# Early reuse of the x2 tiles by ring slot 9, and moving the last x2 and root stores to the sync queue

A Trainium2 kernel in raw Bass, reviewed for correctness before it was run.

## The reference

~~~python
import math
import jax, jax.numpy as jnp
from jax import lax
import numpy as np
D_MODEL = 1024
BATCH = 1
SEQ = 512
DEPTH = 1
DEC_BATCH = 8
DEC_SEQ = 1
PAST_LEN = 4096
PAGE_SIZE = 128
D_MIX = D_MODEL
D_SSM = D_MIX // 2
D_GMLP = D_MIX - D_SSM
SSM_GROUP = 16
N_SSM_GROUPS = D_SSM // SSM_GROUP
SSM_STATE = 64
CHUNK = 128
N_GMLP_HEADS = 4
GMLP_HEAD = D_GMLP // N_GMLP_HEADS
N_EXPERT_GROUPS = 4
EXPERTS_PER_GROUP = 8
N_EXPERTS = N_EXPERT_GROUPS * EXPERTS_PER_GROUP
TOP_K_INNER = 2
D_EXPERT = D_MODEL // 2
D_IN = 2 * D_SSM + 2 * D_GMLP
EPS = 1e-6
DT_MIN = 1e-3
DT_MAX = 1e-1
kernel_name = 'hymba_s5_gmlp_hmoe_step'
def _rmsnorm(x, g):
    xf = x.astype(jnp.float32)
    y = xf * lax.rsqrt(jnp.mean(xf * xf, axis=-1, keepdims=True) + EPS) * g.astype(jnp.float32)
    return y.astype(x.dtype)
def _cplx_affine_combine(e1, e2):
    a1r, a1i, b1r, b1i = e1
    a2r, a2i, b2r, b2i = e2
    ar = a2r * a1r - a2i * a1i
    ai = a2r * a1i + a2i * a1r
    br = a2r * b1r - a2i * b1i + b2r
    bi = a2r * b1i + a2i * b1r + b2i
    return (ar, ai, br, bi)
def _ssm(xa, h0_re, h0_im, lam_re, lam_im, log_dt, b_re, b_im, c_re, c_im, d_skip):
    f32 = jnp.float32
    lam_re = lam_re.astype(f32)
    lam_im = lam_im.astype(f32)
    dt = jnp.exp(log_dt.astype(f32))[:, None]
    mag = jnp.exp(lam_re * dt)
    ang = lam_im * dt
    lb_re = mag * jnp.cos(ang)
    lb_im = mag * jnp.sin(ang)
    den = lam_re * lam_re + lam_im * lam_im
    nr = lb_re - 1.0
    ni = lb_im
    k_re = (nr * lam_re + ni * lam_im) / den
    k_im = (ni * lam_re - nr * lam_im) / den
    b_re = b_re.astype(f32)
    b_im = b_im.astype(f32)
    bb_re = k_re[:, :, None] * b_re - k_im[:, :, None] * b_im
    bb_im = k_re[:, :, None] * b_im + k_im[:, :, None] * b_re
    bu_re = jnp.einsum('nlgh,gph->nlgp', xa, bb_re)
    bu_im = jnp.einsum('nlgh,gph->nlgp', xa, bb_im)
    h0_re = h0_re.astype(f32)
    h0_im = h0_im.astype(f32)
    bu_re = bu_re.at[:, 0].add(lb_re * h0_re - lb_im * h0_im)
    bu_im = bu_im.at[:, 0].add(lb_re * h0_im + lb_im * h0_re)
    a_re = jnp.broadcast_to(lb_re, bu_re.shape)
    a_im = jnp.broadcast_to(lb_im, bu_im.shape)
    _, _, h_re, h_im = lax.associative_scan(_cplx_affine_combine, (a_re, a_im, bu_re, bu_im), axis=1)
    y = (jnp.einsum('nlgp,ghp->nlgh', h_re, c_re.astype(f32))
         - jnp.einsum('nlgp,ghp->nlgh', h_im, c_im.astype(f32))
         + d_skip.astype(f32) * xa)
    return y, h_re[:, -1], h_im[:, -1]
def _spatial_gate(v, w_s, b_s):
    n, l = v.shape[0], v.shape[1]
    n_chunks = -(-l // CHUNK)
    pad = n_chunks * CHUNK - l
    vp = jnp.pad(v, ((0, 0), (0, pad), (0, 0), (0, 0)))
    vp = vp.reshape(n, n_chunks, CHUNK, N_GMLP_HEADS, GMLP_HEAD)
    mask = jnp.tril(jnp.ones((CHUNK, CHUNK), dtype=bool))
    w = jnp.where(mask[None], w_s, jnp.zeros_like(w_s)).astype(v.dtype)
    s = jnp.einsum('hij,ncjhd->ncihd', w, vp) + jnp.transpose(b_s).astype(v.dtype)[None, None, :, :, None]
    return s.reshape(n, n_chunks * CHUNK, N_GMLP_HEADS, GMLP_HEAD)[:, :l]
def _moe(h, p):
    f32 = jnp.float32
    n, l, d = h.shape
    t = h.reshape(n * l, d)
    gl = (t @ p['w_router_group']).astype(f32) + p['b_router_group'].astype(f32)
    pg = jax.nn.softmax(gl, axis=-1)
    gi = jnp.argmax(gl, axis=-1)
    p_top = jnp.take_along_axis(pg, gi[:, None], axis=1)
    el = ((t @ p['w_router_expert']).astype(f32) + p['b_router_expert'].astype(f32))
    el = el.reshape(-1, N_EXPERT_GROUPS, EXPERTS_PER_GROUP)
    el_sel = jnp.take_along_axis(el, gi[:, None, None], axis=1)[:, 0]
    pe = jax.nn.softmax(el_sel, axis=-1)
    wv, wi = lax.top_k(pe, TOP_K_INNER)
    wv = wv / jnp.sum(wv, axis=-1, keepdims=True) * p_top
    eidx = gi[:, None] * EXPERTS_PER_GROUP + wi
    combine = jnp.einsum('tk,tke->te', wv, jax.nn.one_hot(eidx, N_EXPERTS, dtype=f32)).astype(t.dtype)
    out = jnp.zeros_like(t)
    for e in range(N_EXPERTS):
        a = t @ p['w_gate'][e]
        u = t @ p['w_up'][e]
        out = out + combine[:, e:e + 1] * ((jax.nn.silu(a) * u) @ p['w_down'][e])
    return out.reshape(n, l, d)
def _layer(x, h0_re, h0_im, p):
    n, l = x.shape[0], x.shape[1]
    dt = x.dtype
    hn = _rmsnorm(x, p['norm1_g'])
    z = hn @ p['w_in']
    xa, ga, ub, vb = jnp.split(z, [D_SSM, 2 * D_SSM, 2 * D_SSM + D_GMLP], axis=-1)
    xa_f = xa.astype(jnp.float32).reshape(n, l, N_SSM_GROUPS, SSM_GROUP)
    y_a, h_re, h_im = _ssm(xa_f, h0_re, h0_im, p['lam_re'], p['lam_im'], p['log_dt'],
                           p['ssm_b_re'], p['ssm_b_im'], p['ssm_c_re'], p['ssm_c_im'], p['ssm_d'])
    y_a = (jax.nn.gelu(y_a.reshape(n, l, D_SSM), approximate=False)
           * jax.nn.sigmoid(ga.astype(jnp.float32))).astype(dt)
    ub = jax.nn.gelu(ub, approximate=False)
    vb = jax.nn.gelu(vb, approximate=False).reshape(n, l, N_GMLP_HEADS, GMLP_HEAD)
    vb = _rmsnorm(vb, p['gmlp_norm_g'])
    s = _spatial_gate(vb, p['gmlp_w_s'], p['gmlp_b_s'])
    y_b = ub * s.reshape(n, l, D_GMLP)
    mix = jnp.concatenate([_rmsnorm(y_a, p['out_norm_ssm_g']), _rmsnorm(y_b, p['out_norm_gmlp_g'])], axis=-1)
    x = x + mix @ p['w_out']
    x = x + _moe(_rmsnorm(x, p['norm2_g']), p)
    return x, h_re, h_im, vb.reshape(n, l, D_GMLP)
def setup_inputs(seed: int = 0) -> dict:
    key = jax.random.key(seed)
    ks = jax.random.split(key, 32)
    f32 = jnp.float32
    nrm = lambda k, shape, scale: jax.random.normal(k, shape, f32) * scale
    n_idx = jnp.arange(SSM_STATE, dtype=f32)
    inp = {}
    inp['x_prompt'] = nrm(ks[0], (BATCH, SEQ, D_MODEL), 1.0)
    inp['x_sample'] = nrm(ks[1], (DEC_BATCH, DEC_SEQ, D_MODEL), 1.0)
    inp['state_ssm_re'] = nrm(ks[2], (DEPTH, DEC_BATCH, N_SSM_GROUPS, SSM_STATE), 0.5)
    inp['state_ssm_im'] = nrm(ks[3], (DEPTH, DEC_BATCH, N_SSM_GROUPS, SSM_STATE), 0.5)
    inp['norm1_g'] = 1.0 + nrm(ks[4], (DEPTH, D_MODEL), 0.01)
    inp['w_in'] = nrm(ks[5], (DEPTH, D_MODEL, D_IN), D_MODEL ** -0.5)
    inp['lam_re'] = -0.5 + nrm(ks[6], (DEPTH, N_SSM_GROUPS, SSM_STATE), 0.01)
    inp['lam_im'] = math.pi * n_idx + nrm(ks[7], (DEPTH, N_SSM_GROUPS, SSM_STATE), 0.01)
    inp['log_dt'] = jax.random.uniform(ks[8], (DEPTH, N_SSM_GROUPS), f32, math.log(DT_MIN), math.log(DT_MAX))
    inp['ssm_b_re'] = nrm(ks[9], (DEPTH, N_SSM_GROUPS, SSM_STATE, SSM_GROUP), (2 * SSM_GROUP) ** -0.5)
    inp['ssm_b_im'] = nrm(ks[10], (DEPTH, N_SSM_GROUPS, SSM_STATE, SSM_GROUP), (2 * SSM_GROUP) ** -0.5)
    inp['ssm_c_re'] = nrm(ks[11], (DEPTH, N_SSM_GROUPS, SSM_GROUP, SSM_STATE), (2 * SSM_STATE) ** -0.5)
    inp['ssm_c_im'] = nrm(ks[12], (DEPTH, N_SSM_GROUPS, SSM_GROUP, SSM_STATE), (2 * SSM_STATE) ** -0.5)
    inp['ssm_d'] = nrm(ks[13], (DEPTH, N_SSM_GROUPS, SSM_GROUP), 1.0)
    inp['gmlp_norm_g'] = 1.0 + nrm(ks[14], (DEPTH, N_GMLP_HEADS, GMLP_HEAD), 0.01)
    inp['gmlp_w_s'] = nrm(ks[15], (DEPTH, N_GMLP_HEADS, CHUNK, CHUNK), CHUNK ** -0.5)
    inp['gmlp_b_s'] = 1.0 + nrm(ks[16], (DEPTH, N_GMLP_HEADS, CHUNK), 0.1)
    inp['out_norm_ssm_g'] = 1.0 + nrm(ks[17], (DEPTH, D_SSM), 0.01)
    inp['out_norm_gmlp_g'] = 1.0 + nrm(ks[18], (DEPTH, D_GMLP), 0.01)
    inp['w_out'] = nrm(ks[19], (DEPTH, D_MIX, D_MODEL), D_MIX ** -0.5)
    inp['norm2_g'] = 1.0 + nrm(ks[20], (DEPTH, D_MODEL), 0.01)
    inp['w_router_group'] = nrm(ks[21], (DEPTH, D_MODEL, N_EXPERT_GROUPS), D_MODEL ** -0.5)
    inp['b_router_group'] = nrm(ks[22], (DEPTH, N_EXPERT_GROUPS), 0.01)
    inp['w_router_expert'] = nrm(ks[23], (DEPTH, D_MODEL, N_EXPERTS), D_MODEL ** -0.5)
    inp['b_router_expert'] = nrm(ks[24], (DEPTH, N_EXPERTS), 0.01)
    inp['w_gate'] = nrm(ks[25], (DEPTH, N_EXPERTS, D_MODEL, D_EXPERT), D_MODEL ** -0.5)
    inp['w_up'] = nrm(ks[26], (DEPTH, N_EXPERTS, D_MODEL, D_EXPERT), D_MODEL ** -0.5)
    inp['w_down'] = nrm(ks[27], (DEPTH, N_EXPERTS, D_EXPERT, D_MODEL), D_EXPERT ** -0.5)
    inp['final_norm_g'] = 1.0 + nrm(ks[28], (D_MODEL,), 0.01)
    return inp
def reference(x_prompt, x_sample, state_ssm_re, state_ssm_im, norm1_g, w_in, lam_re, lam_im, log_dt,
              ssm_b_re, ssm_b_im, ssm_c_re, ssm_c_im, ssm_d, gmlp_norm_g, gmlp_w_s, gmlp_b_s,
              out_norm_ssm_g, out_norm_gmlp_g, w_out, norm2_g, w_router_group, b_router_group,
              w_router_expert, b_router_expert, w_gate, w_up, w_down, final_norm_g):
    sdt = state_ssm_re.dtype
    xp = x_prompt
    xs = x_sample
    re_p, im_p, re_s, im_s, v_s = [], [], [], [], []
    zeros_state = jnp.zeros((x_prompt.shape[0], N_SSM_GROUPS, SSM_STATE), jnp.float32)
    for i in range(DEPTH):
        p = dict(norm1_g=norm1_g[i], w_in=w_in[i], lam_re=lam_re[i], lam_im=lam_im[i], log_dt=log_dt[i],
                 ssm_b_re=ssm_b_re[i], ssm_b_im=ssm_b_im[i], ssm_c_re=ssm_c_re[i], ssm_c_im=ssm_c_im[i],
                 ssm_d=ssm_d[i], gmlp_norm_g=gmlp_norm_g[i], gmlp_w_s=gmlp_w_s[i], gmlp_b_s=gmlp_b_s[i],
                 out_norm_ssm_g=out_norm_ssm_g[i], out_norm_gmlp_g=out_norm_gmlp_g[i], w_out=w_out[i],
                 norm2_g=norm2_g[i], w_router_group=w_router_group[i], b_router_group=b_router_group[i],
                 w_router_expert=w_router_expert[i], b_router_expert=b_router_expert[i],
                 w_gate=w_gate[i], w_up=w_up[i], w_down=w_down[i])
        xp, hr_p, hi_p, _ = _layer(xp, zeros_state, zeros_state, p)
        xs, hr_s, hi_s, vrows = _layer(xs, state_ssm_re[i], state_ssm_im[i], p)
        re_p.append(hr_p.astype(sdt))
        im_p.append(hi_p.astype(sdt))
        re_s.append(hr_s.astype(sdt))
        im_s.append(hi_s.astype(sdt))
        v_s.append(vrows)
    y_prompt = _rmsnorm(xp, final_norm_g)
    y_sample = _rmsnorm(xs, final_norm_g)
    return (y_prompt, y_sample, jnp.stack(re_p), jnp.stack(im_p), jnp.stack(re_s), jnp.stack(im_s), jnp.stack(v_s))
_drawn_inputs = setup_inputs
def setup_inputs(seed=0):
    import zlib
    import numpy as np
    out = dict(_drawn_inputs(seed))
    spreads = {}
    factors = {'norm1_g': 4.18,
     'lam_re': 4.241,
     'gmlp_norm_g': 5.839,
     'out_norm_ssm_g': 6.797,
     'out_norm_gmlp_g': 6.647,
     'norm2_g': 3.692,
     'b_router_group': 4.774,
     'b_router_expert': 5.1,
     'final_norm_g': 5.466}
    for name, (base, spread) in spreads.items():
        noise = np.random.default_rng([zlib.crc32(name.encode()), seed]).standard_normal(out[name].shape)
        drawn = base * np.exp(spread * noise) if base else spread * noise
        out[name] = __import__('jax').numpy.asarray(drawn.astype(out[name].dtype))
    for name, factor in factors.items():
        out[name] = (out[name] * factor).astype(out[name].dtype)
    return out
~~~

## The kernel before

This version passed the check below.

Parts that the change does not touch are left out, as marked.

~~~python
import itertools
import math
from contextlib import ExitStack
import concourse.bass as bass
from concourse import mybir
D = 1024
DS = 512
NP_, NS = 512, 8
NTOK = NP_ + NS
NT = 5
ROWS = [128, 128, 128, 128, NS]
KD = D // 128
NQ, NST = 16, 128
T = 4
NB = NP_ // T
UC = NB + 2 * NS
YC = NB + NS
HC = YC + 1
HALF = NTOK // 2
NH = 4
NG, EPG, NE = 4, 8, 32
DE = 512
C = 64
NX = 2 * NTOK // C
NSLOT, UNIT = 10, 4096
FRONT_SLOTS = 6
ARENA = FRONT_SLOTS * UNIT
EPS = 1e-6
EMPTY = 2048
ROW = DE + 4
TWO_PI = 2.0 * math.pi
TWO_PI_IN, PI_IN = 6.283185, 3.1415925
MAGIC = 12582912.0
# ... lines 34 to 36 left out
BIG = 1e38
def build(nc, a, o):
    f32, i32, bf16 = mybir.dt.float32, mybir.dt.int32, mybir.dt.bfloat16
    ALU, ACT, AX = mybir.AluOpType, mybir.ActivationFunctionType, mybir.AxisListType
    ctx = ExitStack()
    with ctx:
        def sb(name, shape, dt=f32):
            return ctx.enter_context(nc.sbuf_tensor(name, shape, dt))
        def sem(name):
            return ctx.enter_context(nc.semaphore(name))
        x2_d = nc.dram_tensor("x2_d", (2 * NTOK, ROW), f32, kind="Internal").ap()
        y2_d = nc.dram_tensor("y2_d", (2 * NTOK, D), f32, kind="Internal").ap()
        mem = sb("mem", [128, ARENA + 24928])
        ring = mem[:, 0:NSLOT * UNIT].rearrange("p (s n) -> p s n", n=UNIT)
        front_c = sb("front_c", [128, 3072])
        def cut(at, *shape):
# ... lines 53 to 66 left out
        QT = at_word(0, NQ, 2, 160)
        MT = at_word(5120, NQ, 128)
        U = at_word(7168, NQ, UC)
        H = at_word(9472, 2, NQ, HC)
# ... lines 71 to 80 left out
        CT = at_word(17440, 2, NQ, 16)
        xTg = at_word(17952, KD, NTOK)
        PT = at_word(17952, NQ, 2, NST)
# ... lines 84 to 86 left out
        rot = at_word(32768, 2, NQ, NB)
        junk = [at_word(41984 + D * t if t < 4 else 32768, D) for t in range(NT)]
        diag = at_word(33792, NT, 128)
        z4 = at_word(13856, 4, DS)[0:NS]
# ... lines 91 to 97 left out
        WT = at_word(47176, NH, 128)
# ... lines 99 to 120 left out
        squared = [cut(0, D), cut(2048, D)]
        x2 = view(12288, NT, D)
        gfb = view(18432, D)
        xg = view(19456, 2, ROW)
        xgT = view(21504, 2, KD, C)
        hT = view(22528, 2, 4, C)
        yst = cut(0, 2, DE)
        y_kept = cut(1024, D)
        gated = cut(2048, 2, DE)
        sg, hh = gated, gated
        yin = ring[:, 6:9, :].rearrange("p s (c n) -> p (s c) n", n=D)
        ident = sb("ident", [128, 128])
        tiny = sb("tiny", [128, 96])
# ... lines 134 to 148 left out
        LG = early(0, NT, 36)
# ... lines 150 to 171 left out
        brb = small(336, 36)
        xxg = view(17408, ROW)
        xyst = xxg[:, 0:DE]
        xhT = view(23040, 4, C)
        xxgT = view(23296, KD, C)
        xsg = view(23296, DE)
        xhh = xsg
        xprod = view(17408, 2 * NT, NE)
# ... lines 180 to 195 left out
        tokens = cut(1024, NTOK)[64:128]
        x2_root = tiny[:, 0:20].rearrange("p (t w) -> p t w", w=4)
        of_last = small(1016, 2, NT, 2, 2)
        cw3 = as_bf16(small(1056, NT * 2 * 4)).rearrange("p (t j e w) -> p t j e w", t=NT, j=2, e=2)
        tok_cw = tiny[64:128, 92:96]
        psA = ctx.enter_context(nc.psum_tensor("psA", [128, 4, 512], f32))
        psB = ctx.enter_context(nc.psum_tensor("psB", [128, 4, 512], f32))
# ... lines 203 to 212 left out
            sem, "vb_ps vbp_ps vb_ev z4_rdy vbs_sum".split())
        ptst_rdy, qt_rdy, turn_rdy, rot_rdy = map(sem, "ptst_rdy qt_rdy turn_rdy rot_rdy".split())
        xa_ps, ua_copied, ub_copied, pt_ps, pt_copied, m_ps, m_copied, v_ps, v_used = map(
            sem, "xa_ps ua_copied ub_copied pt_ps pt_copied m_ps m_copied v_ps v_used".split())
        ga_ps, sig_ev, gr, vbn, dec_rdy, dec_used, h_rdy, h0_rdy, hout_rdy = map(
            sem, "ga_ps sig_ev gr vbn dec_rdy dec_used h_rdy h0_rdy hout_rdy".split())
        s_ps, s_ev, ub_ps, u_ev, yb_rdy, sqb_rdy, sumb_ps, rtb_rdy, mixb_rdy = map(
            sem, "s_ps s_ev ub_ps u_ev yb_rdy sqb_rdy sumb_ps rtb_rdy mixb_rdy".split())
        y_ps, y_ev, ya_rdy, sqa_rdy, suma_ps, rta_rdy, mixa_rdy = map(
            sem, "y_ps y_ev ya_rdy sqa_rdy suma_ps rta_rdy mixa_rdy".split())
        o_ps, o_ev, o_sc = sem("o_ps"), sem("o_ev"), sem("o_sc")
        wo_used = sem("wo_used")
        n2sq, n2rt, rest_in, x2T_ps, x2T_ev, lg_ps, lg_ev, wr_rdy, rt_rdy = map(
            sem, "n2sq n2rt rest_in x2T_ps x2T_ev lg_ps lg_ev wr_rdy rt_rdy".split())
        ex_in, ex_out, oh_rdy, pre_ps, tot_ps, slot_rdy, tbl_ps, tbl_rdy = map(
            sem, "ex_in ex_out oh_rdy pre_ps tot_ps slot_rdy tbl_ps tbl_rdy".split())
        iota_rdy, vals_rdy, xslot_rdy, xtbl_ps, xtbl_rdy = map(
            sem, "iota_rdy vals_rdy xslot_rdy xtbl_ps xtbl_rdy".split())
        gu_half, ig_rdy, is_rdy, gu_part = map(sem, "gu_half ig_rdy is_rdy gu_part".split())
        xx_ig, xx_in, xx_T, xx_Tev, xx_gu, xx_sg, xx_h, xx_hT, xx_hTev, xx_dn, xx_y, xx_out = map(
            sem, ("xx_ig xx_in xx_T xx_Tev xx_gu xx_sg xx_h xx_hT xx_hTev xx_dn xx_y xx_out").split())
        xg_in = [sem(f"xg_in{u}") for u in range(2)]
        y_out = [sem(f"y_out{u}") for u in range(2)]
        xgT_ps, xgT_ev, gu_ps, sg_rdy, h_done, hT_ps, hT_ev, dn_ps, y_cp = map(
            sem, "xgT_ps xgT_ev gu_ps sg_rdy h_done hT_ps hT_ev dn_ps y_cp".split())
        y_in = [sem(f"y_in{t}") for t in range(NT)]
        x2_out, root_out, zero_out, tokens_rdy, cw3_rdy, cw_ps, picks_rdy, rest_out, y_last = map(
            sem, "x2_out root_out zero_out tokens_rdy cw3_rdy cw_ps picks_rdy rest_out y_last".split())
        f_acc, f_ps, f_sum, f_sq, f_rt, f_done, f_out = map(sem, "f_acc f_ps f_sum f_sq f_rt f_done f_out".split())
        block = ctx.enter_context(nc.Block())
        w_gu = a["w_gu"]
        w_dn = a["w_down"]
        ORDER = (0, 4, 1, 2, 3)
        LAST_ORDER = (0, 1, 4, 2, 3)
        LAST_PS = [psA[:, 0:2, :], psA[:, 2:4, :], psB[:, 0:2, :], psA[:, 0:2, :], psB[0:NS, 2:4, :]]
        IN_PSUM = (0, 1)
        PRIOR = {6: 2, 7: 3 + 3, 9: 3}
        PIECES = {0: ((0, 1), (1, 2), (2, 4)), 1: ((0, 2), (2, 4))}
        UNITS = [(0, 0), (0, 1)]
        for e in range(1, NE - 2):
            UNITS += [(e, 0), (e, 1), (e - 1, 2)]
        UNITS += [(NE - 3, 2)] + [(e, j) for e in range(NE - 2, NE) for j in range(3)]
        def place_of(e, j):
            q = UNITS.index((e, j))
            before = PRIOR.get(q % NSLOT, 0) + (len(PIECES.get(q % NSLOT, (0,))) - 1 if q >= NSLOT else 0)
            return q % NSLOT, (q // NSLOT + 1 + before) * 16
        X_ROWS = [3, 2]
        IN_GROUP = [0, 1, 2, 2, 3, 3, 3, 3]
        def as8(s):
            return ring[:, s, :].rearrange("p (k n) -> p k n", k=KD)
        def as4(s):
            return ring[:, s, :].rearrange("p (k n) -> p k n", k=4)
        def by_pair(ps):
            return ps[:, :, :].rearrange("p a (b c) -> p (a b) c", c=256)
        def xsrc(t):
            return (a["x_prompt"][0, t * 128:(t + 1) * 128, :] if t < 4
                    else a["x_sample"].rearrange("b l d -> (b l) d"))
        def u_copy(ql, e, half):
            ps = (psA, psB)[half]
            src = ps[32 * ql:32 * ql + 32, :, 0:256].rearrange("p (m h) (b j) -> p j m h b", h=2, j=T)[:, 3 - e]
            dst = U[32 * e:32 * e + 32, :, NS:NS + NB].rearrange("p (x l) (h b) -> p l x h b", l=4, h=2)[:, ql, 2 * half:2 * half + 2]
            return dst, src
        U_SAMPLE = {3: 0, 0: NS + NB}
        def u_sample(ql, e, half):
            at, ps = U_SAMPLE[e], (psA, psB)[half]
            src = ps[32 * ql:32 * ql + 32, :, 256:256 + NS].rearrange("p (m h) n -> p h m n", h=2)[:, 1]
            dst = U[32 * e:32 * e + 32, :, at:at + NS].rearrange("p (x l) n -> p l x n", l=4)[:, ql, 2 * half:2 * half + 2]
            return dst, src
        own = {0: psA[:, 2:4, :], 1: psB[:, 0:2, :], 2: psB[:, 2:4, :], 3: psA[:, 2:4, :], 4: psA[:, 0:2, :]}
        def x2_rows(t):
            return x2_d[256 * t:256 * t + 2 * ROWS[t], :].rearrange("(p h) n -> p h n", h=2)
        def stored(eng, n, u):
            if not isinstance(n, int) or n > 0:
                eng.wait_ge(y_out[u], n * 16)
        @block.sync
        def _(sp):
            def unit(s, src):
                sp.dma_start(src[0], src[1]).then_inc(w_full[s], 16)
            for k in range(KD):
                sp.dma_start(xTg[:, k, :], a["x_T"][k]).then_inc(in_k[IN_GROUP[k]], 16)
                sp.dma_start(as8(6)[:, k, :], a["w_vb"][k]).then_inc(in_k[IN_GROUP[k]], 16)
            for t in range(NT):
                sp.dma_start(x2[0:ROWS[t], t, :], xsrc(t)).then_inc(x_in[t // 3], 16)
            unit(7, (ring[:, 7, :], a["w_xa"]))
            sp.wait_ge(vbp_ps, 1)
            unit(6, (ring[:, 6, :], a["w_ga"]))
            sp.wait_ge(xa_ps, 4)
            unit(7, (ring[:, 7, :], a["w_ub"]))
            sp.wait_ge(ga_ps, 4)
            unit(6, (ring[:, 6, :], a["w_out"][1]))
            sp.wait_ge(vbn, NT)
            sp.dma_start(o[6].rearrange("o b l n -> (o b l) n"), vbs[0:NS]).then_inc(st_out, 16)
            sp.wait_ge(hout_rdy, 1)
            for r in range(2):
                sp.dma_start(o[2 + r], hfin[:, r]).then_inc(st_out, 16)
                sp.dma_start(o[4 + r], hnew[:, r]).then_inc(st_out, 16)
            sp.wait_ge(consts, 5)
            sp.dma_start(y2_d[0:1024, :].rearrange("(a p) n -> p a n", p=128), zeros.unsqueeze(1).to_broadcast([128, 8, D])).then_inc(zero_out, 16)
            sp.dma_start(y2_d[1024:2 * NTOK, :], zeros[0:2 * NTOK - 1024]).then_inc(zero_out, 16)
            sp.wait_ge(ub_ps, 4)
            unit(7, (ring[:, 7, :], a["w_out"][0]))
            def load(q):
                e, j = UNITS[q]
                s = q % NSLOT
                unit(s, (ring[:, s, :], w_dn[e] if j == 2 else w_gu[2 * e + j]))
            def load_by_blocks(q):
                e, j = UNITS[q]
                s = q % NSLOT
                for k in range(4):
                    block = slice(2 * DE * k, 2 * DE * k + 2 * DE)
                    unit(s, (ring[:, s, block], (w_dn[e] if j == 2 else w_gu[2 * e + j])[:, block]))
            def store_x2(n):
                t = ORDER[n]
                sp.wait_ge(o_ev, n + 1)
                sp.dma_start(x2_rows(t)[:, :, 0:DE], x2[0:ROWS[t], t, :].rearrange("p (h n) -> p h n", h=2)).then_inc(x2_out, 16)
            sp.wait_ge(s_ev, NH)
            sp.dma_start(g2, a["norm2_g"]).then_inc(rest_in, 16)
            sp.dma_start(brb[:, 0:NG], a["b_router_group"].to_broadcast([128, NG])).then_inc(rest_in, 16)
            sp.dma_start(brb[:, NG:], a["b_router_expert"].to_broadcast([128, NE])).then_inc(rest_in, 16)
            sp.wait_ge(mixb_rdy, 4)
            sp.dma_start(wr, a["w_router"]).then_inc(rest_in, 16)
            sp.wait_ge(y_ps, 4)
            for q in range(3):
                load(q)
            sp.wait_ge(ya_rdy, 1)
            for q in (3, 4, 5, 8):
                load(q)
            for n in range(NT - 1):
                store_x2(n)
            sp.wait_ge(wo_used, 1)
            load(6)
            sp.wait_ge(o_ev, NT)
            sp.dma_start(x2_rows(3)[:, 0, 0:DE], x2[:, 3, 0:DE]).then_inc(x2_out, 16)
            sp.wait_ge(o_ps, NT + 1)
            load_by_blocks(7)
            sp.wait_ge(x2_out, 16 * (NT + 1))
            sp.wait_ge(n2sq, NT + 1)
            load_by_blocks(9)
            def load_piece(q, n):
                e, j = UNITS[q]
                s = q % NSLOT
                k0, k1 = PIECES[s][n]
                sp.dma_start(ring[:, s, 2 * DE * k0:2 * DE * k1],
                             (w_dn[e] if j == 2 else w_gu[2 * e + j])[:, 2 * DE * k0:2 * DE * k1]).then_inc(w_full[s], 16)
            sp.wait_ge(gu_part, 1)
            load_piece(NSLOT, 0)
            sp.wait_ge(gu_part, 2)
            load_piece(NSLOT, 1)
            sp.wait_ge(gu_half, 1)
            load_piece(NSLOT, 2)
            sp.wait_ge(gu_part, 3)
            load_piece(NSLOT + 1, 0)
            sp.wait_ge(gu_ps, 1)
            load_piece(NSLOT + 1, 1)
            for q in range(NSLOT + 2, 3 * NE):
                e_old, j_old = UNITS[q - NSLOT]
                if j_old == 0:
                    sp.wait_ge(gu_half, e_old + 1)
                elif j_old == 1:
                    sp.wait_ge(gu_ps, e_old + 1)
                else:
                    sp.wait_ge(dn_ps, e_old + 1)
                load(q)
            sp.dma_start(gfb, a["final_norm_g"].unsqueeze(0).to_broadcast([128, D])).then_inc(rest_in, 16)
            sp.wait_ge(gu_ps, NE - 2)
            sp.wait_ge(dn_ps, NE - 2)
            def residual(t):
                sp.dma_start(x2[0:ROWS[t], t, :].rearrange("p (h n) -> p h n", h=2), x2_rows(t)[:, :, 0:DE]).then_inc(y_in[t], 16)
            for t in LAST_ORDER[0:3]:
                residual(t)
            sp.wait_ge(rest_out, 1)
            for u in range(2):
                sp.wait_ge(y_out[u], 16 * (NE // 2 - 1))
            for n, t in enumerate(LAST_ORDER):
# ... lines 387 to 391 left out
            for n, t in enumerate(LAST_ORDER):
                sp.wait_ge(f_done, n + 1)
                dst = o[0][0, t * 128:(t + 1) * 128, :] if t < 4 else o[1].rearrange("b l d -> (b l) d")
                sp.dma_start(dst, x2[0:ROWS[t], t, :]).then_inc(f_out, 16)
            sp.wait_ge(f_out, 16 * NT)
        @block.scalar
        def _(act):
            A = nc.scalar.activation
# ... lines 400 to 425 left out
            for t in range(NT):
                act.wait_ge(x_in[t // 3], X_ROWS[t // 3] * 16)
                ins = A(junk[t][0:ROWS[t]], x2[0:ROWS[t], t, :], ACT.Square, accum_out=st[0:ROWS[t], t:t + 1])
            link(ins)
            A(st[:, 8:13], st[:, 0:5], ACT.Sqrt, scale=1.0 / D, bias=epsc[:, :]).then_inc(rms_rdy, 1)
# ... lines 431 to 439 left out
            def squares(t):
                v = vb[:, t, :] if t < 4 else vbs[0:NS]
                for h in range(NH):
                    A(vsq[:, t, 128 * h:128 * h + 128] if t < 4 else vsq_s[h][0:NS], v[:, 128 * h:128 * h + 128], ACT.Square,
                      accum_out=st[0:ROWS[t], 24 + 4 * t + h:25 + 4 * t + h])
            act.wait_ge(vb_ev, 4)
# ... lines 446 to 520 left out
            act.wait_ge(suma_ps, 1)
            act.wait_ge(mixb_rdy, 4)
            root_of_sums(rta_rdy)
            def square(n, t):
                r = ROWS[t]
                act.wait_ge(o_ev, n + 1)
                A(squared[n % 2][0:r], x2[0:r, t, :], ACT.Square, accum_out=ss[0:r, 0, t:t + 1]).then_inc(n2sq, 1)
                act.wait_ge(n2sq, n + 1)
                A(ss[0:r, 1, t:t + 1], ss[0:r, 0, t:t + 1], ACT.Sqrt, scale=1.0 / D, bias=epsc[0:r, :]).then_inc(n2rt, 1)
            def store_root(n, t):
                r = ROWS[t]
                act.wait_ge(rt_rdy, n + 1 if n < NT - 1 else NT + 1)
                act.dma_start(x2_rows(t)[:, :, DE:ROW], x2_root[0:r, t:t + 1, :].to_broadcast([r, 2, 4])).then_inc(root_out, 16)
            def x2T_copy(n, t):
                act.wait_ge(x2T_ps, n + 1)
                r = ROWS[t]
                if t < 4:
                    A(hn2T[:, :, 0:r], own[t].rearrange("p a (b n) -> p (a b) n", n=128), ACT.Copy).then_inc(x2T_ev, 1)
                else:
                    A(hn2T_s, own[t][:, 0, 0:KD * NS].rearrange("p (k n) -> p k n", k=KD), ACT.Copy).then_inc(x2T_ev, 1)
            square(0, 0)
            act.wait_ge(o_ps, 2)
            for g in range(4):
                ins = A(tsm[g // 2][:, g % 2, :], own[4][32 * g:32 * g + NS, 0, :], ACT.Copy)
            ins.then_inc(o_sc, 1)
            x2T_copy(0, 0)
            act.wait_ge(o_ev, 2)
            store_root(0, 0)
            for n in range(1, NT - 1):
                square(n, ORDER[n])
                x2T_copy(n, ORDER[n])
                store_root(n, ORDER[n])
            act.wait_ge(o_ev, NT)
            A(squared[0][:, 0:512], x2[:, 3, 0:512], ACT.Square, accum_out=half_ss).then_inc(n2sq, 1)
            for h in range(2):
                act.wait_ge(x2T_ps, NT + h)
                if h:
                    act.wait_ge(o_ev, NT + 1)
                    act.dma_start(x2_rows(3)[:, 1, 0:DE], x2[:, 3, DE:D]).then_inc(x2_out, 16)
                A(hn2T[:, 4 * h:4 * h + 4, :], own[3][:, h, :].rearrange("p (b n) -> p b n", n=128), ACT.Copy).then_inc(x2T_ev, 1)
            A(squared[0][:, 512:1024], x2[:, 3, 512:1024], ACT.Square, accum_out=ss[:, 0, 3:4]).then_inc(n2sq, 1)
            act.wait_ge(n2sq, NT + 1)
            act.wait_ge(rt_rdy, NT)
            A(ss[:, 1, 3:4], ss[:, 0, 3:4], ACT.Sqrt, scale=1.0 / D, bias=half_mean).then_inc(n2rt, 1)
            store_root(NT - 1, 3)
            act.wait_ge(ex_in, 1)
            A(ex[:, :, :], ex[:, :, :], ACT.Exp).then_inc(ex_out, 1)
            A(fx[:, 0:1], epsc[:, :], ACT.Silu)
            act.wait_ge(xtbl_rdy, 1)
            def further(x0, x1, other):
                with act.If(x0 < x1), act.Fori(x0, x1) as x:
                    act.wait_ge(xx_gu, x + 1)
                    A(xsg[64:128], other[0:64, 1, :], ACT.Silu, scale=xxg[0:64, DE:DE + 1]).then_inc(xx_sg, 1)
                    act.wait_ge(xx_hT, x + 1)
                    A(xhT, other[:, 2, 0:256].rearrange("p (k c) -> p k c", k=4), ACT.Copy).then_inc(xx_hTev, 1)
                    act.wait_ge(xx_dn, x + 1)
                    A(xyst, other[:, 0, :], ACT.Copy).then_inc(xx_y, 1)
            def tile_step(s, i, u, before=True):
                ps, other = (psA, psB)[u], (psA, psB)[1 - u]
                x0 = act.value_load(xb[0:1, bass.ds(s, 1)], min_val=0, max_val=NX)
                x1 = act.value_load(xb[0:1, bass.ds(s + 1, 1)], min_val=0, max_val=NX)
                further(x0, x1, other)
                act.wait_ge(gu_ps, s + 1)
                A(sg[64:128, u, :], ps[0:64, 1, :], ACT.Silu, scale=root_of[0:64, u:u + 1]).then_inc(sg_rdy, 1)
                if before:
                    tail(s - 1, i, 1 - u)
            def tail(s, n_stored, u):
                ps = (psA, psB)[u]
                act.wait_ge(hT_ps, s + 1)
                A(hT[:, u, :, :], ps[:, 2, 0:256].rearrange("p (k c) -> p k c", k=4), ACT.Copy).then_inc(hT_ev, 1)
                act.wait_ge(dn_ps, s + 1)
                stored(act, n_stored, u)
                A(yst[:, u, :], ps[:, 3, :], ACT.Copy).then_inc(y_cp, 1)
            tile_step(0, 0, 0, before=False)
            tile_step(1, 0, 1)
            tile_step(2, 0, 0)
            with act.Fori(1, NE // 2 - 2) as i:
                tile_step(i * 2 + 1, i, 1)
                tile_step(i * 2 + 2, i, 0)
            tile_step(NE - 3, NE // 2 - 2, 1)
            tail(NE - 3, NE // 2 - 2, 1)
# ... lines 602 to 620 left out
            for n, t in enumerate(LAST_ORDER):
                r = ROWS[t]
                if t in IN_PSUM:
                    act.wait_ge(f_ps, n + 1)
                    total = LAST_PS[t]
                else:
                    act.wait_ge(f_sum, n + 1 - len(IN_PSUM))
                    total = x2[0:r, t, :].rearrange("p (a n) -> p a n", a=2)
                A(yin[0:r, 2 * t, :].rearrange("p (a n) -> p a n", a=2), total, ACT.Square, accum_out=fx[0:r, t:t + 1]).then_inc(f_sq, 1)
                act.wait_ge(f_sq, n + 1)
                A(ss[0:r, 2, t:t + 1], fx[0:r, t:t + 1], ACT.Sqrt, scale=1.0 / D, bias=epsc[0:r, :]).then_inc(f_rt, 1)
        @block.vector
        def _(dve):
            V = nc.vector
# ... lines 635 to 641 left out
            def ts(out, x, s1, s2, op1, op2=None):
                return V.tensor_scalar(out, x, s1, s2, op1) if op2 is None else V.tensor_scalar(out, x, s1, s2, op1, op2)
            V.memset(epsc[:, :], EPS)
            V.memset(halfpi[:, :], math.pi / 2)
# ... lines 646 to 677 left out
            P = lambda r, e: Lp[:, r, :, e]
# ... lines 679 to 700 left out
            def input_map(r):
                link(tt(prod1, Lb(0), Bx(r), ALU.mult))
                link(tt(prod2, Lb(1), Bx(1 - r), ALU.mult))
                for g in range(2):
                    h = slice(64 * g, 64 * g + 64)
                    ins = tt(PTst[h, :, r, :, 16 * g:16 * g + 16], prod1[h], prod2[h],
                             ALU.subtract if r == 0 else ALU.add)
                return ins
            link(input_map(0))
# ... lines 710 to 740 left out
            def output_map(r):
                link(tt(prodq1, Lq(0), Cx(r), ALU.mult))
                link(tt(prodq2, Lq(1), Cx(1 - r), ALU.mult))
                for g in range(2):
                    h = slice(64 * g, 64 * g + 64)
                    ins = tt(QTe[h, :, r, :, 16 * g:16 * g + 16], prodq1[h], prodq2[h], ALU.subtract)
                return ins
# ... lines 748 to 768 left out
            for t in range(NT):
                r = ROWS[t]
                v = vb[:, t, :] if t < 4 else vbs[0:NS]
                for h in range(NH):
                    hs = slice(128 * h, 128 * h + 128)
                    ins = V.scalar_tensor_tensor(v[:, hs], v[:, hs], st[0:r, 44 + 4 * t + h:45 + 4 * t + h], gmg[0:r, hs],
                                                 ALU.mult, ALU.mult)
# ... lines 776 to 779 left out
            for w in range(4):
                q4 = slice(4 * w, 4 * w + 4)
                B = [T4[:, w % 2, k].rearrange("p (q b) -> p q b", q=4) for k in range(4)]
                F = [T4[:, w % 2, k] for k in range(4)]
# ... lines 784 to 820 left out
            def add_square(sq, ready, m):
                dve.wait_ge(ready, m + 1)
                ins = tt(sq[:, 0, :], sq[:, 0, :], sq[:, m, :], ALU.add)
                if m < 3:
                    link(ins)
                else:
                    ins.then_inc(ready, 1)
            for m in range(4):
# ... lines 829 to 874 left out
            def root(n, t):
                r = ROWS[t]
                dve.wait_ge(n2rt, n + 1)
                V.reciprocal(x2_root[0:r, t, :], ss[0:r, 1, t:t + 1].to_broadcast([r, 4])).then_inc(rt_rdy, 1)
            def first_of(oh, hit, count):
                n = hit.shape[-1]
                link(V.tensor_tensor_scan(count, one32[0:hit.shape[0], 0:n], hit, 0.0, ALU.mult, ALU.add))
                return V.scalar_tensor_tensor(oh, count, 1.0, hit, ALU.is_equal, ALU.mult)
            def top_two(n, t):
                r = ROWS[t]
                dve.wait_ge(lg_ps, n + 1)
                dve.wait_ge(rt_rdy, n + 1 if n < NT - 1 else NT + 1)
                lg = own[t][0:r, 0, 64 * n:64 * n + 36]
                ins = V.scalar_tensor_tensor(LG[0:r, t, :], lg, x2_root[0:r, t, 0:1], brb[0:r], ALU.mult, ALU.add)
                ins.then_inc(lg_ev, 1)
                dve.wait_ge(lg_ev, n + 1)
                gl, el = LG[0:r, t, 0:NG], LG[0:r, t, NG:]
                top = rs[0:r, 0, t:t + 1]
                link(V.tensor_reduce(top, gl, AX.X, ALU.max))
                link(V.tensor_scalar(s4[0:r, 0, :], gl, top, None, ALU.is_ge))
                link(first_of(s4[0:r, 2, :], s4[0:r, 0, :], s4[0:r, 1, :]))
                link(V.tensor_scalar(s4[0:r, 2, :], s4[0:r, 2, :], -1.0, BIG, ALU.add, ALU.mult))
                mine, hit1, count1, hit2, count2 = (s32[0:r, k, :] for k in range(5))
                link(tt(mine.rearrange("p (g e) -> p g e", g=NG), el.rearrange("p (g e) -> p g e", g=NG),
                        s4[0:r, 2, :].unsqueeze(2).to_broadcast([r, NG, EPG]), ALU.add))
                link(V.max(m8[0:r, t, :], mine))
                oh1, oh2 = oh12[0:r, t, 0, :], oh12[0:r, t, 1, :]
                m1, m2 = m8[0:r, t, 0:1], m8[0:r, t, 1:2]
# ... lines 903 to 912 left out
            def place(n, t):
# ... lines 914 to 918 left out
                tt(row_oh[0:r, t], rank_at[0:r].unsqueeze(1).to_broadcast([r, 2, C]),
                   Wp[0:r, t, :].unsqueeze(2).to_broadcast([r, 2, C]), ALU.is_equal).then_inc(slot_rdy, 1)
            for n, t in enumerate(ORDER[0:4]):
                if t < 4:
                    dve.wait_ge(o_ps, n + 1)
                    dve.wait_ge(x_in[t // 3], X_ROWS[t // 3] * 16)
                    x2t = x2[:, t, :].rearrange("p (h n) -> p h n", h=2)
                    ins = tt(x2t, own[t], x2t, ALU.add)
                else:
                    dve.wait_ge(o_sc, 1)
                    dve.wait_ge(x_in[1], X_ROWS[1] * 16)
                    x2s = x2[0:NS, 4, :].rearrange("p (h n) -> p h n", h=2)
                    link(tt(x2s, x2s, tsm[0], ALU.add))
                    ins = tt(x2s, x2s, tsm[1], ALU.add)
                ins.then_inc(o_ev, 1)
                root(n, t)
                if n == 2:
# ... lines 936 to 943 left out
            def add_half(h):
                dve.wait_ge(o_ps, NT + h)
                half = x2[:, 3, 512 * h:512 * h + 512]
                tt(half, own[3][:, h, :], half, ALU.add).then_inc(o_ev, 1)
            dve.wait_ge(x_in[1], X_ROWS[1] * 16)
            add_half(0)
            place(3, 2)
            dve.wait_ge(n2sq, NT)
            V.tensor_scalar(half_mean, half_ss, 1.0 / D, EPS, ALU.mult, ALU.add).then_inc(rt_rdy, 1)
            add_half(1)
            root(4, 3)
# ... lines 955 to 966 left out
            R = lambda j: rs[:, j, :]
            tt(ex[:, :, 0:NG], LG[:, :, 0:NG], R(0).unsqueeze(2).to_broadcast([128, NT, NG]), ALU.subtract)
            tt(ex[:, :, NG], m8[:, :, 1], m8[:, :, 0], ALU.subtract).then_inc(ex_in, 1)
            W = lambda ap: ap.rearrange("p t j -> p (t j)")
# ... lines 971 to 974 left out
            link(V.tensor_scalar(xt, xt, MAGIC, None, ALU.add))
            link(V.tensor_scalar(xt, xt, -MAGIC, 0.0, ALU.add, ALU.max))
            link(V.tensor_tensor_scan(xs, one32, xt, 0.0, ALU.mult, ALU.add))
            V.tensor_copy(xb[0:1, 1:NE + 1], xs[0:1]).then_inc(xslot_rdy, 1)
# ... lines 979 to 1002 left out
            def xT_copy(s, u):
                dve.wait_ge(xgT_ps, s + 1)
                V.tensor_copy(root_of[:, u:u + 1], xg[:, u, DE:DE + 1])
                turned_rows(xgT[:, u], (psA, psB)[u][:, 0, :]).then_inc(xgT_ev, 1)
            def further_xT(x, ps):
# ... lines 1008 to 1010 left out
            def further(x0, x1, ps, other, turned=False):
                with dve.If(x0 < x1), dve.Fori(x0, x1) as x:
                    if not turned:
                        further_xT(x, ps)
                    dve.wait_ge(xx_sg, x + 1)
                    gated_by(xhh[0:64], xsg[64:128], other[64:128, 1, :], xxg[64:128, DE:DE + 1]).then_inc(xx_h, 1)
                    if turned:
                        with dve.If(x + 1 < x1):
# ... lines 1019 to 1077 left out
            def add_rows(t):
                r = ROWS[t]
                dve.wait_ge(y_in[t], 48)
                for j in range(2):
                    ins = V.scalar_tensor_tensor(x2[0:r, t, :], yin[0:r, 2 * t + j, :], cw[0:r, j, t:t + 1], x2[0:r, t, :],
                                                 ALU.mult, ALU.add)
                    if j == 0:
# ... lines 1085 to 1088 left out
            def add_kept(n, t):
                dve.wait_ge(f_ps, n + 1)
                dve.wait_ge(f_acc, n + 1)
                x2t = x2[0:ROWS[t], t, :].rearrange("p (a n) -> p a n", a=2)
                tt(x2t, x2t, LAST_PS[t], ALU.add).then_inc(f_sum, 1)
            def scaled(n, t):
                r = ROWS[t]
                total = LAST_PS[t] if t in IN_PSUM else x2[0:r, t, :].rearrange("p (a n) -> p a n", a=2)
                dve.wait_ge(f_rt, n + 1)
                link(V.reciprocal(ss[0:r, 3, t:t + 1], ss[0:r, 2, t:t + 1]))
                V.scalar_tensor_tensor(x2[0:r, t, :].rearrange("p (a n) -> p a n", a=2), total, ss[0:r, 3, t:t + 1],
                                       gfb[0:r].rearrange("p (a n) -> p a n", a=2), ALU.mult, ALU.mult).then_inc(f_done, 1)
            dve.wait_ge(rest_in, 16 * 5)
# ... lines 1102 to 1107 left out
            scaled(NT - 1, LAST_ORDER[NT - 1])
        @block.gpsimd
        def _(pool):
            G = nc.gpsimd
# ... lines 1112 to 1158 left out
            ins.then_inc(vals_rdy, 1)
            pool.wait_ge(x2_out, 16 * (NT + 1))
            pool.wait_ge(root_out, 16 * NT)
            pool.wait_ge(tbl_rdy, 1)
            def gather(dst, rows_ap):
# ... lines 1164 to 1170 left out
            def wait_before(signal, count):
                count = count if isinstance(count, int) else pool.to_reg(count)
                pool.wait_ge(tbl_rdy, 1)
                pool.wait_ge(signal, count)
            def fetch_first(s):
                gather(xg[:, s, :], tbl[:, s, 0:1]).then_inc(xg_in[s], 16)
            def fetch(s, u):
                G.tensor_copy(ig[:, u:u + 1], tbl[:, bass.ds(s, 1), 0]).then_inc(ig_rdy, 1)
                wait_before(ig_rdy, s - 1)
                gather(xg[:, u, :], ig[:, u:u + 1]).then_inc(xg_in[u], 16)
            def store(s, n_stored, u):
                stored(pool, n_stored, u)
# ... lines 1183 to 1233 left out
            G.memset(igx[:, 0:1], 0).then_inc(rest_out, 1)
        @block.tensor
        def _(pe):
            def mm(out, lhsT, rhs, start, stop):
                return nc.tensor.matmul(out, lhsT, rhs, start=start, stop=stop, skip_group_check=True)
            def tr(out, in_):
                p = in_.shape[0]
                b0 = in_.base_partition() if callable(in_.base_partition) else in_.base_partition
                return nc.tensor.transpose(out, in_, ident[b0:b0 + p, b0:b0 + p])
            def keep_busy(n, out=psB[:, 1, 0:128]):
# ... lines 1244 to 1270 left out
            BLOCKS, EVEN = ((0, 256), (256, NTOK)), ((0, HALF), (HALF, NTOK))
            pe.wait_ge(w_full[7], 16)
            for m in range(4):
# ... lines 1274 to 1277 left out
                if m == 3:
                    pe.wait_ge(z4_rdy, 1)
                to_T((psA, psB)[m // 2], 2 * (m % 2), as8(7), m, BLOCKS, hn_rdy if m == 0 else None).then_inc(xa_ps, 1)
            pe.wait_ge(ptst_rdy, 1)
            pe.wait_ge(ua_copied, 2)
# ... lines 1283 to 1360 left out
            def out_half(t, j, halves=(0, 1)):
                for h in halves:
                    for k in range(4):
                        if t == 0:
                            pe.wait_ge(mixb_rdy if j else mixa_rdy, k + 1)
                        ins = mm(own[t][:, h, :], mix[j][:, k, 128 * t:128 * t + 128],
                                 wo[j][:, k, 512 * h:512 * h + 512], j == 1 and k == 0, j == 0 and k == 3)
                return ins
            def turn(n, t):
                r = ROWS[t]
                pe.wait_ge(o_ev, n + 1)
                for k in range(KD):
                    ins = tr(own[t][:, k // 4, 128 * (k % 4):128 * (k % 4) + r] if t < 4 else own[t][:, 0, NS * k:NS * k + NS],
                             x2[0:r, t, 128 * k:128 * k + 128])
                ins.then_inc(x2T_ps, 1)
            def turn_half(h):
                pe.wait_ge(o_ev, NT + h)
                for k in range(4):
                    ins = tr(own[3][:, h, 128 * k:128 * k + 128], x2[:, 3, 512 * h + 128 * k:512 * h + 128 * k + 128])
                ins.then_inc(x2T_ps, 1)
            def logits_half(h):
                pe.wait_ge(x2T_ev, NT + h)
# ... lines 1383 to 1475 left out
            def gate_up(out, xT, e, half=None, halfway=None):
                for k in range(KD):
# ... lines 1478 to 1480 left out
                    if k % 4 == 0:
                        pe.wait_ge(w_full[unit], count)
                    w = as8(unit)
                    mm(out[0:64], xT[:, k, :], w[:, 2 * (k % 4), :], k == 0, k == KD - 1)
# ... lines 1485 to 1494 left out
            def down(out, hT_, e):
                unit, count = place_of(e, 2)
                pe.wait_ge(w_full[unit], count)
                for k in range(4):
                    for h in range(2):
# ... lines 1500 to 1532 left out
            def turn_rows(s):
                wait_before(xg_in[s % 2], (s // 2 + 1) * 16)
                x_T((psA, psB)[s % 2][:, 0, :], xg[:, s % 2, :]).then_inc(xgT_ps, 1)
            def bound(k):
# ... lines 1537 to 1555 left out
            keep_busy(5)
            pe.wait_ge(xg_in[0], 16)
            x_T(psA[:, 0, :], xg[:, 0, :]).then_inc(xgT_ps, 1)
            further_table()
# ... lines 1560 to 1614 left out
_NAMES = ['x_prompt', 'x_sample', 'x_T', 'w_xa', 'w_ga', 'w_ub', 'w_vb', 'pack', 'b_T', 'c_T', 'ws_T', 'gmlp_norm_g',
          'gmlp_b_s', 'w_out', 'norm2_g', 'w_router', 'b_router_group', 'b_router_expert', 'w_gu', 'w_down', 'final_norm_g']
_OUTS = [(1, NP_, D), (NS, 1, D), (128, NQ), (128, NQ), (128, NS, NQ), (128, NS, NQ), (1, NS, 1, DS)]
def kernel(**inputs):
# ... lines 1619 to 1654 left out
    for name in _NAMES:
        v = np.ascontiguousarray(given[name])
        arrays[f"in_{name}"] = v
        args[name] = nc.dram_tensor(f"in_{name}", v.shape, mybir.dt.from_np(v.dtype), kind="ExternalInput").ap()
    outs = [nc.dram_tensor(f"out_{i}", s, mybir.dt.float32, kind="ExternalOutput").ap() for i, s in enumerate(_OUTS)]
# ... lines 1660 to 1666 left out
~~~

## The change

Ring slot 9 occupies the same SBUF words as x2 tiles 0 to 3. The change loads each 1024-word block of the slot as soon as its tile has been stored, squared and transposed, instead of loading all four blocks at the end. The last half of x2 tile 3 and its root are stored from the sync queue, so the scalar engine issues two fewer DMAs on its critical path. Slot 7 is loaded in two halves around those stores, and the last block of slot 9 is held until the first gather has landed.

~~~diff
--- before.py
+++ after.py
@@ -245,9 +245,9 @@
         ORDER = (0, 4, 1, 2, 3)
         LAST_ORDER = (0, 1, 4, 2, 3)
         LAST_PS = [psA[:, 0:2, :], psA[:, 2:4, :], psB[:, 0:2, :], psA[:, 0:2, :], psB[0:NS, 2:4, :]]
         IN_PSUM = (0, 1)
-        PRIOR = {6: 2, 7: 3 + 3, 9: 3}
+        PRIOR = {6: 2, 7: 3 + 1, 9: 3}
         PIECES = {0: ((0, 1), (1, 2), (2, 4)), 1: ((0, 2), (2, 4))}
         UNITS = [(0, 0), (0, 1)]
         for e in range(1, NE - 2):
             UNITS += [(e, 0), (e, 1), (e - 1, 2)]
@@ -314,14 +314,18 @@
             def load(q):
                 e, j = UNITS[q]
                 s = q % NSLOT
                 unit(s, (ring[:, s, :], w_dn[e] if j == 2 else w_gu[2 * e + j]))
-            def load_by_blocks(q):
+            def load_blocks(q, k0, k1):
                 e, j = UNITS[q]
                 s = q % NSLOT
-                for k in range(4):
-                    block = slice(2 * DE * k, 2 * DE * k + 2 * DE)
-                    unit(s, (ring[:, s, block], (w_dn[e] if j == 2 else w_gu[2 * e + j])[:, block]))
+                words = slice(2 * DE * k0, 2 * DE * k1)
+                unit(s, (ring[:, s, words], (w_dn[e] if j == 2 else w_gu[2 * e + j])[:, words]))
+            def reuse_tile(n):
+                sp.wait_ge(x2_out, 16 * max(n + 1, 2))
+                sp.wait_ge(x2T_ps, n + 1)
+                sp.wait_ge(n2sq, n + 1)
+                load_blocks(9, ORDER[n], ORDER[n] + 1)
             def store_x2(n):
                 t = ORDER[n]
                 sp.wait_ge(o_ev, n + 1)
                 sp.dma_start(x2_rows(t)[:, :, 0:DE], x2[0:ROWS[t], t, :].rearrange("p (h n) -> p h n", h=2)).then_inc(x2_out, 16)
@@ -336,19 +340,29 @@
                 load(q)
             sp.wait_ge(ya_rdy, 1)
             for q in (3, 4, 5, 8):
                 load(q)
-            for n in range(NT - 1):
-                store_x2(n)
+            store_x2(0)
+            store_x2(1)
+            reuse_tile(0)
+            store_x2(2)
+            reuse_tile(2)
+            store_x2(3)
+            reuse_tile(3)
             sp.wait_ge(wo_used, 1)
             load(6)
             sp.wait_ge(o_ev, NT)
             sp.dma_start(x2_rows(3)[:, 0, 0:DE], x2[:, 3, 0:DE]).then_inc(x2_out, 16)
             sp.wait_ge(o_ps, NT + 1)
-            load_by_blocks(7)
+            load_blocks(7, 0, 2)
+            sp.wait_ge(o_ev, NT + 1)
+            sp.dma_start(x2_rows(3)[:, 1, 0:DE], x2[:, 3, DE:D]).then_inc(x2_out, 16)
+            sp.wait_ge(rt_rdy, NT + 1)
+            sp.dma_start(x2_rows(3)[:, :, DE:ROW], x2_root[:, 3:4, :].to_broadcast([128, 2, 4])).then_inc(root_out, 16)
+            load_blocks(7, 2, 4)
             sp.wait_ge(x2_out, 16 * (NT + 1))
-            sp.wait_ge(n2sq, NT + 1)
-            load_by_blocks(9)
+            sp.wait_ge(xg_in[0], 16)
+            load_blocks(9, 3, 4)
             def load_piece(q, n):
                 e, j = UNITS[q]
                 s = q % NSLOT
                 k0, k1 = PIECES[s][n]
@@ -553,17 +567,13 @@
             act.wait_ge(o_ev, NT)
             A(squared[0][:, 0:512], x2[:, 3, 0:512], ACT.Square, accum_out=half_ss).then_inc(n2sq, 1)
             for h in range(2):
                 act.wait_ge(x2T_ps, NT + h)
-                if h:
-                    act.wait_ge(o_ev, NT + 1)
-                    act.dma_start(x2_rows(3)[:, 1, 0:DE], x2[:, 3, DE:D]).then_inc(x2_out, 16)
                 A(hn2T[:, 4 * h:4 * h + 4, :], own[3][:, h, :].rearrange("p (b n) -> p b n", n=128), ACT.Copy).then_inc(x2T_ev, 1)
             A(squared[0][:, 512:1024], x2[:, 3, 512:1024], ACT.Square, accum_out=ss[:, 0, 3:4]).then_inc(n2sq, 1)
             act.wait_ge(n2sq, NT + 1)
             act.wait_ge(rt_rdy, NT)
             A(ss[:, 1, 3:4], ss[:, 0, 3:4], ACT.Sqrt, scale=1.0 / D, bias=half_mean).then_inc(n2rt, 1)
-            store_root(NT - 1, 3)
             act.wait_ge(ex_in, 1)
             A(ex[:, :, :], ex[:, :, :], ACT.Exp).then_inc(ex_out, 1)
             A(fx[:, 0:1], epsc[:, :], ACT.Silu)
             act.wait_ge(xtbl_rdy, 1)
~~~

## The check

The check is the build for the chip, then a run in the instruction-level simulator with its race detector on. The run must end, and the outputs must be finite and agree with the reference within bounds. The ways it can end:

A. it passes
B. a data race: two accesses to the same memory (SBUF, PSUM or DRAM) that nothing orders, a PSUM bank conflict among them
C. a semaphore race: a wait that different increments can meet, or an increment or clear that is not ordered with a wait and can change what the wait sees
D. deadlock or hang: instructions wait on each other for ever, whether the build finds the cycle, the simulator stops, or the run times out
E. NaN or inf turns up in an output or on the way
F. wrong values: finite, but they differ from the reference by more than the check allows
G. a read of memory that was never written or still holds another tile's data, or an access out of bounds
H. the build refuses the kernel: no space, an operand or instruction that the hardware rules do not allow, or a check of the builder such as low-precision accumulation
I. the chip stops the program with an error

## The review, before the run

**Slot 9 over x2.** `ring` slot 9 is words 36864–40960 of `mem`. `x2 = view(12288, NT, D)` appears to start at 24576 + 12288 = 36864. Block k of the slot is then exactly tile k, and tile 4 lies beyond it. `ORDER = (0, 4, 1, 2, 3)`, so `reuse_tile(0)`, `(2)` and `(3)` write tiles 0, 1 and 2. `load_blocks(9, 3, 4)` writes tile 3.

**Readers of a tile before it is overwritten.**
- The DVE add is ordered by `o_ev`, which `store_x2` waits for first.
- The ACT square is ordered by `sp.wait_ge(n2sq, n + 1)`. `square(n, ...)` raises it once per n, in order.
- The PE transpose is ordered by `sp.wait_ge(x2T_ps, n + 1)`. `turn` raises it on its last transpose.
- The store DMA is ordered by `x2_out`. At the three calls exactly 2, 3 and 4 stores have been issued, and the waits are 32, 48 and 64. Each wait therefore covers every store in flight, and no partial count can stand in for a missing one. `max(n + 1, 2)` provides this for n = 0. With the ACT store gone, SP is the only queue raising `x2_out`.

**Tile 3.** `rt_rdy` goes 4 (roots), 5 (`half_mean`), 6 (`root(4, 3)`). SP waits for 6, which implies `n2rt` 5, hence `n2sq` 6. ACT has by then passed `x2T_ps` 6, so both squares and both half transposes are finished. `x2_out` 96 = 4 + 2 stores. Dropping the explicit `n2sq` wait loses nothing.

**Waits removed from ACT.** The second-half square reads `x2[:, 3, 512:1024]` and no longer follows `act.wait_ge(o_ev, NT + 1)`. ACT still waits for `x2T_ps` 6, and `turn_half(1)` waits for `o_ev` 6 before raising it. The order holds through the PE. The same chain covers overwriting the upper half of `hn2T`: `add_half(1)` follows `place(3, 2)` on DVE, and PE waits for it. The lost `rt_rdy` 6 wait is covered by `ex_in`, which DVE raises after `root(4, 3)`.

**Root store.** SP reads `x2_root[:, 3:4, :]` after `rt_rdy` 6. The shape and destination equal those of `store_root` with r = 128. `root_out` gets four increments from ACT and one from SP. The visible wait is Pool's full 80, so the mix of queues is harmless.

**Weight counts.** Slot 7 has w_xa, w_ub, w_out[0] and two halves, which makes 80. `place_of` gives (0 + 1 + 4) * 16 = 80, and the next trip gives 96. Slot 9 still has four blocks, 64 = (0 + 1 + 3) * 16. The bounds 0:2048 and 2048:4096 cover slot 7. Both loads follow `o_ps` 6, when w_out[0] is no longer read.

**Deadlock.** The new SP waits need PE turns, ACT squares and DVE roots. Those need w_out, the router weights and x, all issued earlier by SP. `xg_in[0]` needs `x2_out` 96, `root_out` 80 and `tbl_rdy`; SP has issued its share of the stores before waiting. The routing work needs no expert weights from slots 6, 7 or 9.

**`xg_in[0]` as a wait.** The next gather on this semaphore refills the same `xg` buffer, which PE reads only after 16, so it should follow the first gather's completion. Sixteen then means the first gather landed.

**Numerics.** No arithmetic changes.

**Least trusted place.** The early writes in `reuse_tile` deserve the least trust. A reader of x2 in the omitted DVE or PE lines, such as a warm-up operand, would now race. The visible routing path reads `own`, `LG` and `x2_root` rather than x2, and nothing shown contradicts the listed waits.

Chances: A 88%, B 5%, C 2%, D 2%, E 0.5%, F 1%, G 0.5%, H 0.5%, I 0.5%.

Forecast: A

## The result

The version passed the check. It also gave the right result on a Trainium2 chip.

## An earlier try

An earlier version of this change failed with a semaphore race:

~~~text
SemaphoreRace: Activation (I-595) increments semaphore 237:x2_out from 80 to 96 and is not ordered after SP (I-113)'s wait for it >= 32, which can be met by SP (I-108) (incremented it to 16), SP (I-110) (incremented it to 32) and also by SP (I-110) (incremented it to 32) and this update: on hardware the wait may pass after either.
~~~

From that version to this one:

~~~diff
--- before.py
+++ after.py
@@ -348,18 +348,20 @@
             reuse_tile(2)
             store_x2(3)
             reuse_tile(3)
             sp.wait_ge(wo_used, 1)
             load(6)
             sp.wait_ge(o_ev, NT)
             sp.dma_start(x2_rows(3)[:, 0, 0:DE], x2[:, 3, 0:DE]).then_inc(x2_out, 16)
             sp.wait_ge(o_ps, NT + 1)
             load_blocks(7, 0, 2)
+            sp.wait_ge(o_ev, NT + 1)
+            sp.dma_start(x2_rows(3)[:, 1, 0:DE], x2[:, 3, DE:D]).then_inc(x2_out, 16)
             sp.wait_ge(rt_rdy, NT + 1)
             sp.dma_start(x2_rows(3)[:, :, DE:ROW], x2_root[:, 3:4, :].to_broadcast([128, 2, 4])).then_inc(root_out, 16)
             load_blocks(7, 2, 4)
             sp.wait_ge(x2_out, 16 * (NT + 1))
             sp.wait_ge(xg_in[0], 16)
             load_blocks(9, 3, 4)
             def load_piece(q, n):
                 e, j = UNITS[q]
                 s = q % NSLOT
@@ -560,21 +562,18 @@
             store_root(0, 0)
             for n in range(1, NT - 1):
                 square(n, ORDER[n])
                 x2T_copy(n, ORDER[n])
                 store_root(n, ORDER[n])
             act.wait_ge(o_ev, NT)
             A(squared[0][:, 0:512], x2[:, 3, 0:512], ACT.Square, accum_out=half_ss).then_inc(n2sq, 1)
             for h in range(2):
                 act.wait_ge(x2T_ps, NT + h)
-                if h:
-                    act.wait_ge(o_ev, NT + 1)
-                    act.dma_start(x2_rows(3)[:, 1, 0:DE], x2[:, 3, DE:D]).then_inc(x2_out, 16)
                 A(hn2T[:, 4 * h:4 * h + 4, :], own[3][:, h, :].rearrange("p (b n) -> p b n", n=128), ACT.Copy).then_inc(x2T_ev, 1)
             A(squared[0][:, 512:1024], x2[:, 3, 512:1024], ACT.Square, accum_out=ss[:, 0, 3:4]).then_inc(n2sq, 1)
             act.wait_ge(n2sq, NT + 1)
             act.wait_ge(rt_rdy, NT)
             A(ss[:, 1, 3:4], ss[:, 0, 3:4], ACT.Sqrt, scale=1.0 / D, bias=half_mean).then_inc(n2rt, 1)
             act.wait_ge(ex_in, 1)
             A(ex[:, :, :], ex[:, :, :], ACT.Exp).then_inc(ex_out, 1)
             A(fx[:, 0:1], epsc[:, :], ACT.Silu)
             act.wait_ge(xtbl_rdy, 1)
~~~

## Which parts matter

Each of these was run through the same check:

- the change without its part at lines 557 to 559 (from `if h:`) of the kernel before: failed with a data race ("RaceCondition: Single-core race (core 0) / WRITE(x2_d) without proper synchronization with prior op WRITE(x2_d) that updates x2_out to 96, but this WRITE only waited on x2_out >= 0. Both are SDMA packets (numbered per (queue, engine) ring, over the whole run, in the order their producers registered them): prior is packets on HWDGE queue of SP (qSPDynamicHW) engines 0,1,2,3,4,5,6,7,8,9,10,11,12,13,14,15 (#54 on engine 0); current is packets on HWDGE queue of Activation (qActDynamicHW) engines 0,1,2,3,4,5,6,7,8,9,10,11,12,13,14,15 (#10 on engine 0): differ")

## Why

**Counts on `x2_out`.** This is the riskiest place, and the earlier try decides it. `reuse_tile(n)` waits for `16 * max(n + 1, 2)`, which gives 32, 48 and 64 for n = 0, 2 and 3. At those points SP has issued exactly two, three and four stores.

In the earlier try the sixth store, for the second half of tile 3, was still issued by ACT. The first two increments (to 16 and 32) come from `store_x2(0)` and `store_x2(1)`. The only wait for 32 is the one in `reuse_tile(0)`. ACT's store was gated by `o_ev`, `x2T_ps` and ACT's own earlier work, none of which waits for SP to pass that wait. The store of `store_x2(1)` plus ACT's store could therefore make 32 while the store of `store_x2(0)` was still reading tile 0. The block load could then be issued while that store was still reading tile 0. The tool named this: the update "is not ordered after SP (I-113)'s wait for it >= 32".

The cure moves the store to SP, after all three `reuse_tile` calls. Every store that raises `x2_out` is now issued by SP in program order, and each partial wait counts every store issued so far. The version before could mix queues because its visible waits were for the full 96.

By the same reasoning the 48 and 64 waits were exposed too; the tool reported only the wait for 32.

**Moved, not copied.** With ACT's `if h:` lines left in, the check failed with a data race of two writes to `x2_d`, one from the SP queue and one from the ACT queue. Both write the second half of tile 3's rows, and nothing orders them.

**Other readers of each tile.** `sp.wait_ge(x2T_ps, n + 1)` covers the PE transpose and `sp.wait_ge(n2sq, n + 1)` covers the ACT square. For tile 3 the explicit `n2sq` wait is gone, and `sp.wait_ge(rt_rdy, NT + 1)` replaces it. Four roots, `half_mean` and `root(4, 3)` make six. That last root follows `n2rt` 5, which follows `n2sq` 6, and ACT passed `x2T_ps` 6 before its last square.

**ACT's lost `o_ev` wait.** The second square still comes after `x2T_ps` 6, and `turn_half(1)` waits for `o_ev` 6 first. The order passes through PE.

**Weight counts.** Slot 7 receives three front loads and two halves, which is 80, and `PRIOR` 3 + 1 gives the same number. Had `PRIOR` kept 3 + 3, the first use would ask for 112. Unit 7 is (1, 2), so PE would stop in `down` for expert 1. SP's next refill of slot 7 comes later and waits for `dn_ps` 2, which that `down` must raise. Neither could go on (not run).

**`max(n + 1, 2)`.** Without it `reuse_tile(0)` would wait for 16 with two stores in flight, and either store could help to meet it. The Trainium skill's page "DMA: Bandwidth & Descriptors" says engine completions of two transfers on one semaphore can fill a count before the earlier has landed (not run).

**Not settled.** No run leaves out the `x2T_ps` or `n2sq` wait of `reuse_tile`, or `sp.wait_ge(xg_in[0], 16)`. On the visible lines `rt_rdy` 6 and `x2_out` 96 already order the last block load behind tile 3's users. Whether the gather wait is needed for correctness, or only lets the gather go first, is not shown. The helper `view` is left out, so the overlap of slot 9 and `x2` is taken from the description of the change and from the offsets.

## On a chip

The simulator runs one timing, though its race detector also judges other orders, as the message of the earlier try shows. The Trainium skill's page "DMA: Bandwidth & Descriptors" says that the engines of one transfer finish independently and only the full count means the data has landed. Here the result block reports a right result on a Trainium2 chip as well, which supports the ordering but does not try every interleaving. Whether the change saves time is not shown.

## The review in hindsight

The forecast was right. The deciding step was to count the stores in flight at each `reuse_tile` and to add "With the ACT store gone, SP is the only queue raising `x2_out`". That is exactly the property whose absence failed the earlier try.

The review also rebuilt the indirect chains that replace deleted waits, among them `rt_rdy` 6 back to `n2sq` 6, and `x2T_ps` 6 back to `o_ev` 6.

One step is weaker than its conclusion. For `xg_in[0]` it says the next gather "should follow the first gather's completion" and then concludes "Sixteen then means the first gather landed". The line that makes Pool wait for PE before the next gather into that buffer is not among those printed, so this rested on the usual pattern of buffer reuse. The passing run bears it out.

The place named as least trusted, hidden readers of x2, was a fair residual doubt. The runs show that the sharper edges were which queue raises `x2_out` and that the store exists only once.

## What to carry to other kernels

When a wait for the final total of a DMA semaphore is joined by waits for partial totals, list every queue that increments it. An increment from another queue that is not ordered after the partial wait can stand in for one the wait needs, although the final total was safe. So can one from a transfer already issued on the same queue that the count leaves out. When a store moves to another queue, check that the old one is gone, because two unordered writes of the same rows are a race even when they carry the same data. For each wait deleted with it, find the chain through other engines that still gives the order.
